# A change to a kernel

A Trainium2 kernel in raw Bass. Each change is traced through the code before it is run; then its result is given, and at the end why.

## The inputs

From the reference program:

~~~python
D_MODEL = 2048
BATCH = 1
SEQ = 256
DEPTH = 1
MLA_HEADS = 8
MLA_Q_RANK = 768
MLA_KV_RANK = 512
MLA_NOPE = 128
MLA_ROPE = 64
MLA_V = 128
ROPE_THETA = 10000.0
Q_BLOCK = 128
NSA_HEADS = 8
NSA_GROUPS = 2
NSA_HPG = NSA_HEADS // NSA_GROUPS
NSA_DK = 192
NSA_DV = 128
CMP_LEN = 32
CMP_STRIDE = 16
CMP_HIDDEN = 256
SLC_LEN = 64
SLC_TOPN = 16
WINDOW = 512
N_BRANCH = 3
NSA_Q_BLOCK = 64
REL_BUCKETS = 32
REL_MAX_DIST = 128
D_FF = 5632
EPS = 1e-6
MIX_WIDTH = MLA_HEADS * MLA_V + NSA_HEADS * NSA_DV
IN_SPLITS = (
    MLA_Q_RANK,
    MLA_KV_RANK,
    MLA_ROPE,
    NSA_HEADS * NSA_DK,
    N_BRANCH * NSA_GROUPS * NSA_DK,
    N_BRANCH * NSA_GROUPS * NSA_DV,
    NSA_HEADS * N_BRANCH,
)
D_IN = sum(IN_SPLITS)
kernel_name = 'hybrid_mla_nsa_macaron_adaln'
_drawn_inputs = setup_inputs
def setup_inputs(seed: int = 0) -> dict:
    key = jax.random.key(seed)
    keys = iter(jax.random.split(key, 40))
    L, D = DEPTH, D_MODEL
    def nrm(shape, s=1.0):
        return jax.random.normal(next(keys), shape, jnp.float32) * s
    def w(shape, fan_in, s=1.0):
        return nrm(shape, s * fan_in ** -0.5)
    def gain(shape):
        return 1.0 + nrm(shape, 0.02)
    return {
        'x': nrm((BATCH, SEQ, D)),
        'c': nrm((BATCH, D)),
        'w_ada': w((L, D, 9 * D), D, 0.5),
        'b_ada': nrm((L, 9 * D), 0.02),
        'norm_ffn1': gain((L, D)),
        'w1_gate': w((L, D, D_FF), D),
        'w1_up': w((L, D, D_FF), D),
        'w1_down': w((L, D_FF, D), D_FF),
        'norm_mix': gain((L, D)),
        'w_in': w((L, D, D_IN), D),
        'mla_q_norm': gain((L, MLA_Q_RANK)),
        'w_uq': w((L, MLA_Q_RANK, MLA_HEADS * (MLA_NOPE + MLA_ROPE)), MLA_Q_RANK),
        'mla_kv_norm': gain((L, MLA_KV_RANK)),
        'w_ukv': w((L, MLA_KV_RANK, MLA_HEADS * (MLA_NOPE + MLA_V)), MLA_KV_RANK),
        'pe_cmp_k': nrm((L, CMP_LEN, NSA_DK), 0.1),
        'w_cmp_k1': w((L, CMP_LEN * NSA_DK, CMP_HIDDEN), CMP_LEN * NSA_DK),
        'w_cmp_k2': w((L, CMP_HIDDEN, NSA_DK), CMP_HIDDEN),
        'pe_cmp_v': nrm((L, CMP_LEN, NSA_DV), 0.1),
        'w_cmp_v1': w((L, CMP_LEN * NSA_DV, CMP_HIDDEN), CMP_LEN * NSA_DV),
        'w_cmp_v2': w((L, CMP_HIDDEN, NSA_DV), CMP_HIDDEN),
        'rel_bias': nrm((REL_BUCKETS, NSA_HEADS), 0.1),
        'w_out': w((L, MIX_WIDTH, D), MIX_WIDTH),
        'norm_ffn2': gain((L, D)),
        'w2_gate': w((L, D, D_FF), D),
        'w2_up': w((L, D, D_FF), D),
        'w2_down': w((L, D_FF, D), D_FF),
        'norm_final': gain((D,)),
    }
def setup_inputs(seed=0):
    import zlib
    import numpy as np
    out = dict(_drawn_inputs(seed))
    spreads = {}
    factors = {'b_ada': 3.779,
     'norm_ffn1': 8.0,
     'norm_mix': 8.0,
     'mla_q_norm': 8.0,
     'mla_kv_norm': 8.0,
     'pe_cmp_k': 8.0,
     'w_cmp_k1': 3.644,
     'w_cmp_k2': 3.633,
     'pe_cmp_v': 40.092,
     'rel_bias': 24.502,
     'norm_ffn2': 23.001,
     'norm_final': 8.504}
    for name, (base, spread) in spreads.items():
        noise = np.random.default_rng([zlib.crc32(name.encode()), seed]).standard_normal(out[name].shape)
        drawn = base * np.exp(spread * noise) if base else spread * noise
        out[name] = __import__('jax').numpy.asarray(drawn.astype(out[name].dtype))
    for name, factor in factors.items():
        out[name] = (out[name] * factor).astype(out[name].dtype)
    return out
~~~

## The kernel

This version passes the check below. Parts that the changes do not touch are left out, as marked.

~~~python
from contextlib import ExitStack
import numpy as np
import concourse.bass as bass
from concourse import mybir
P = 128
F32 = mybir.dt.float32
F32R = mybir.dt.float32r
ALU = mybir.AluOpType
ACT = mybir.ActivationFunctionType
AX = mybir.AxisListType
D, SEQ, FF = 2048, 256, 5632
TT = SEQ // P
KD = D // P
KF = FF // P
CW = 512
Q_RANK, KV_RANK, ROPE, NOPE, VD = 768, 512, 64, 128, 128
HEADS = 8
DK = NOPE + ROPE
GROUPS, HPG = 2, 4
CMP_LEN, CMP_STRIDE, CMP_HID = 32, 16, 256
N_CMP = (SEQ - CMP_LEN) // CMP_STRIDE + 1
BUCKETS, MAX_DIST = 32, 128
EPS = 1e-6
SCALE = float(DK) ** -0.5
MASKED = -1e30
CMP_IN_REACH = [min(N_CMP, ((t + 1) * P - CMP_LEN) // CMP_STRIDE + 1) for t in range(TT)]
C_Q, C_KV, C_KR = 0, Q_RANK, Q_RANK + KV_RANK
C_NQ = C_KR + ROPE
C_NK = C_NQ + HEADS * DK
C_NV = C_NK + 3 * GROUPS * DK
C_NG = C_NV + 3 * GROUPS * VD
D_IN = C_NG + HEADS * 3
LAST_W = D_IN - (D_IN // CW) * CW
RING = 4
ADA_CHUNKS = 9 * D // CW
START_CHUNKS = 8
START_STEPS = 9
HALF = KD // 2
HALVES = 2 * START_CHUNKS
CMP_PANELS = 24
STAGES = {"gu0": (FF // CW, KD), "dn0": (D // CW, KF // 2), "win": (D_IN // CW + 1, KD // 2),
          "uq": (HEADS * DK // CW, Q_RANK // P // 2), "ukv": (HEADS * 2 * P // CW, KV_RANK // P // 2),
          "wout": (D // CW, KD // 2), "gu1": (FF // CW, KD), "dn1": (D // CW, KF // 2)}
def slot_of(stage, j, last):
    if stage in ("uq", "ukv"):
        return min(range(RING), key=lambda s: last[s])
    panels = STAGES[stage][1]
    whole = panels // RING * RING
    if panels == whole:
        return j % RING
    return j % RING if j < whole - RING else (j - whole + RING) % (RING - 1)
def count_panels():
    table, uses, last, n = {}, [0] * RING, [None] * RING, 0
    for stage, (units, panels) in STAGES.items():
        for u in range(units):
            for j in range(panels):
                s = slot_of(stage, j, last)
                uses[s] += 1
                table[stage, u, j] = (n, uses[s], last[s], s)
                last[s] = n
# ... lines 61 to 67 stand in the diff
             + [("win", u, [0]) for u in (1, 3, 5, 7)] + [("late", 0, [1]), ("late", 1, [0])]
             + [("gu1", u, [0]) for u in range(1, 5)])
    q = START_CHUNKS
    for stage, u, accs in where:
        of[stage, u] = [(q + e, a) for e, a in enumerate(accs)]
        q += len(accs)
    assert q == ADA_CHUNKS
    before, steps, uses, last, step = {}, {}, [0, 0], [None, None], 0
    for (stage, _), chunks in of.items():
        for q, a in chunks:
            if stage in ("start", "dn0"):
                before[q] = (uses[a], last[a], None if last[a] is None else steps[last[a]] + 1)
            else:
                before[q] = (uses[a], q - 1, step - KD + 1)
            uses[a] += 1
            last[a] = q
            steps[q] = step
            step += START_STEPS if stage == "start" else KD
    steps[ADA_CHUNKS] = step
    return of, before, steps
PANELS = count_panels()
ADA_OF, ADA_BEFORE, ADA_STEPS = count_chunks()
LATE = ADA_OF["late", 0][0][0]
class Unit:
    def __init__(self, stage, first, i=None, step=1, times=1):
        self.stage, self.first, self.i, self.step, self.times = stage, first, i, step, times
    def at(self, f):
        v = [f(self.first + r * self.step) for r in range(self.times)]
        if self.i is None or self.times == 1:
            return v[0]
        by = v[1] - v[0]
        assert all(b - a == by for a, b in zip(v, v[1:])), (self.stage, v)
        return self.i * by + v[0]
    def done(self, j):
        return self.at(lambda u: PANELS[self.stage, u, j][0] + 1)
    def slot(self, j):
        return PANELS[self.stage, self.first, j][3]
    def landed(self, j):
        return self.at(lambda u: 16 * PANELS[self.stage, u, j][1])
    def slot_free(self, j):
        if PANELS[self.stage, self.first, j][2] is None:
            return None
        return self.at(lambda u: PANELS[self.stage, u, j][2] + 1)
def units(eng, stage, first, last, step=1):
    times = (last - first) // step
    assert times * step == last - first
    with eng.Fori(0, times) as i:
        for e in range(step):
            yield Unit(stage, first + e, i, step, times)
def before(U):
    return Unit(U.stage, U.first - 1, U.i, U.step, U.times)
def part(U, ring, s):
    if U.stage == "win" and U.first == STAGES["win"][0] - 1:
        return ring[:, s, :].rearrange("p (k n) -> p k n", k=2)[:, :, 0:LAST_W]
    return ring[:, s, :]
def bucket_table():
    dist = SEQ - 1 - np.arange(384)
    n = np.maximum(dist, 0)
    exact = BUCKETS // 2
    nf = np.maximum(n, 1).astype(np.float32)
    large = exact + (np.log(nf / np.float32(exact)) / np.float32(np.log(MAX_DIST / exact))
                     * np.float32(BUCKETS - exact)).astype(np.int32)
    bucket = np.where(n < exact, n, np.minimum(large, BUCKETS - 1))
    table = np.zeros((BUCKETS + 1, 384), np.float32)
    table[bucket, np.arange(384)] = 1.0
    table[:, dist < 0] = 0.0
    table[BUCKETS, dist < 0] = MASKED
    return table
def rope_table():
    inv = np.float32(10000.0) ** (-np.arange(0, ROPE, 2, dtype=np.float32) / np.float32(ROPE))
    ang = np.arange(SEQ, dtype=np.float32)[:, None] * inv[None, :]
    both = np.stack([np.cos(ang), np.sin(ang)], 1).astype(np.float32)
    return np.ascontiguousarray(both.reshape(TT, P, 2, ROPE // 2).transpose(1, 0, 2, 3))
def decoder_layer(nc, x, c, w_ada, b_ada, norm_ffn1, w1_gate, w1_up, w1_down, norm_mix, w_in,
                  mla_q_norm, w_uq, mla_kv_norm, w_ukv, pe_cmp_k, w_cmp_k1, w_cmp_k2, pe_cmp_v,
                  w_cmp_v1, w_cmp_v2, rel_bias, w_out, norm_ffn2, w2_gate, w2_up, w2_down,
                  norm_final, out):
# ... lines 145 to 157 left out
    with ExitStack() as ctx:
# ... lines 159 to 170 left out
        VROWS = {"ffn1": 0, "mix": 16, "ffn2": 32, "q": 48, "kv": 54, "c": 58}
# ... lines 172 to 260 left out
        acc_turned, mod_done = sem("acc_turned"), sem("mod_done")
# ... lines 262 to 270 left out
        nrm = {n: {m: sem(f"{m}_{n}") for m in to_rstd + to_T} for n in ("ffn1", "mix", "ffn2", "mla")}
# ... lines 272 to 286 left out
        NORM_OF = {"gu0": "ffn1", "win": "mix", "gu1": "ffn2", "wout": "o"}
        ada_after = {"gu0": 4, "dn0": 4, "win": 0, "gu1": 4}
        NBANKS = {"ffn1": 1, "mix": 3, "ffn2": 2, "mla": 2, "o": 3}
# ... lines 290 to 292 left out
        SHIFT_OF = {"ffn1": 0, "mix": 3, "ffn2": 6}
        RSTD_USE = {"ffn1": 1, "mix": 2, "ffn2": 3}
# ... lines 295 to 300 left out
        def ada_use(q, p):
            return 2 * (q - START_CHUNKS) + p // RING + 1 + (CMP_PANELS // RING if q >= LATE else 0)
# ... lines 303 to 316 left out
        def _(sp):
# ... lines 318 to 369 left out
            for q in range(START_CHUNKS // 2):
# ... lines 371 to 438 left out
        def _(pool):
# ... lines 440 to 462 left out
            for r in range(KD // 2):
                round_lo("ffn1", r, (hT_hi, hT_lo), 2 * r)
# ... lines 465 to 478 left out
            pool.wait_ge(mod_done, LATE)
# ... lines 480 to 491 left out
        def _(pe):
# ... lines 493 to 511 left out
            def turn_ada(U, e):
# ... lines 513 to 515 left out
                if not (U.stage == "start" and U.first == 0):
                    pe.wait_ge(mod_done, q)
# ... lines 518 to 520 left out
            def start_half(i):
                q = i // 2
                if i == 0:
                    pe.wait_ge(silu_c_done, 2)
                if i % 2 == 0 and q >= 2:
                    pe.wait_ge(acc_step, START_STEPS * (q - 1))
                pe.wait_ge(half_landed[i % RING], 16 * (i // RING + 1))
                for kk in range(HALF):
                    k, g = i % 2 * HALF + kk, kk % 4
                    mm = pe.matmul(ps[32 * g:32 * g + 32, ROW_BANK[q % 2], :], silu_pad[:, k, :],
                                   ada_half[:, i % RING, kk * CW:(kk + 1) * CW], start=k < 4, stop=k >= KD - 4)
                mm.then_inc(half_used, 1)
            def turn_norm(n, r, src):
                nb = NBANKS[n]
                if r >= nb:
                    pe.wait_ge(nrm[n]["T_lo_done" if n == "o" else "tmp_done"], r - nb + 1)
                if n == "o" and r < HEADS // 2:
                    pe.wait_ge(A["o_done"], 2 * (NSA + 2 * r + 2))
                elif n == "o":
                    pe.wait_ge(A["cmp_o"], 2 * r + 2)
                for kk in range(2):
                    for t in range(TT):
                        dst = ps[:, T_BANK + r % nb, (kk * TT + t) * P:(kk * TT + t + 1) * P]
                        mm = pe.transpose(dst, src(2 * r + kk, t), ident[:, :])
                mm.then_inc(nrm[n]["turned"], 1)
            def x_tile(k, t):
                return x_sb[:, t, k * P:(k + 1) * P]
            def spread_rstd(n, bank):
                pe.wait_ge(nrm[n]["xn_done"], 1)
                for t in range(TT):
                    mm = pe.matmul(ps[:, bank, t * P:(t + 1) * P], ones[:, :], diag_r[:, t, :], start=True, stop=True)
                mm.then_inc(rstd_mm, 1)
            def rounds_ahead(n, r, src=x_tile):
                ahead = r + NBANKS[n] - 1
                if r >= 1 and ahead < KD // 2:
                    turn_norm(n, ahead, src)
            def turn_products(f, U):
                pe.wait_ge(gu[f]["prod_done"], U.at(lambda u: 2 * u + 2))
                for b in range(2):
                    for kk in range(2):
                        for t in range(TT):
                            mm = pe.transpose(ps[:, T_BANK + b, (kk * TT + t) * P:(kk * TT + t + 1) * P],
                                              act_sg[:, t, (2 * b + kk) * P:(2 * b + kk + 1) * P], ident[:, :])
                    mm.then_inc(gu[f]["prod_turned"], 1)
            def gate_up_unit(f, U, fresh):
                prev = None if U.first == 0 else before(U)
                for j in range(KD):
                    if fresh:
                        r = j // 2
                        if j % 2 == 0:
                            rounds_ahead(NORM_OF[U.stage], r)
                            pe.wait_ge(nrm[NORM_OF[U.stage]]["T_lo_done"], r + 1)
                    elif j == 0:
                        pe.wait_ge(gu[f]["silu_done"], U.at(lambda u: 2 * u))
                    elif j == 1:
                        pe.wait_ge(gu[f]["prod_done"], U.at(lambda u: 2 * u))
                    panel(U, j, (hT_hi, hT_lo), j // 2 * 2, 2 * (j % 2), j < 2, j >= KD - 2)
                    if j == 13 and (U.stage, U.first) in ADA_OF:
                        turn_ada(U, 0)
                    if not fresh and j == 1:
                        turn_products(f, prev)
            def gate_broadcast(f, c):
                pe.wait_ge(gat[f]["diag_done"], c + 1)
                if c > 0:
                    pe.wait_ge(gat[f]["gate_b_done"], c)
                pe.matmul(ps[:, MISC_BANK, :], ones[:, :], norm_tmp[:, c % 2, :], start=True, stop=True).then_inc(gat[f]["gate_mm"], 1)
            def down_unit(f, U):
                stage, L = U.stage, STAGES[U.stage][1]
                done = res[stage]["bank_read"]
                for j in range(L):
                    if j == L - 2 and U.first == 0:
                        pe.wait_ge(gu[f]["actT_lo_done"], 2 * (FF // CW))
                    def tile_ready(t):
                        if j == 0 and U.first > 0:
                            pe.wait_ge(done, U.at(lambda u: 2 * (u - 1) + t + 1))
                        elif j == 0:
                            pe.wait_ge(gu[f]["silu_done"], 2 * (FF // CW))
                    panel(U, j, (act_hi, act_lo), 2 * j, 0, j == 0, j == L - 1, tile_ready=tile_ready)
                    if j == 20 and f == 0:
                        turn_ada(U, 1)
                    if j == 1 and U.first == 0:
                        turn_products(f, Unit(f"gu{f}", FF // CW - 1))
                    if j == 14 and f == 0:
                        turn_ada(U, 0)
                    if U.first == 0 and j in (8, 10, 12, 14):
                        gate_broadcast(2 * f, (j - 8) // 2)
            pe.wait_ge(const_landed, 16 * 10)
            pe.transpose(ps[:, MISC_BANK, 0:NV], v_rows[:, :], ident[0:NV, 0:NV]).then_inc(v_turned, 1)
            def turn_start(q):
                turn_ada(Unit("start", q), 0)
            def first_panel(j):
                if j % 2 == 0:
                    pe.wait_ge(nrm["ffn1"]["T_lo_done"], j // 2 + 1)
                panel(Unit("gu0", 0), j, (hT_hi, hT_lo), j // 2 * 2, 2 * (j % 2), j < 2, j >= KD - 2)
            start_half(0)
            start_half(1)
            pe.wait_ge(rel_rep_set, 1)
            for h in range(HEADS + 1):
                if h >= 4:
                    pe.wait_ge(rev_done, h - 3)
                pe.matmul(ps[:, h % 4, 0:384], rel_rep[:, h, :], bucket_sb[:, :], start=True, stop=True)\
# ... lines 622 to 647 stand in the diff
            def first_rounds(n, src, added=None):
                for r in range(NBANKS[n]):
                    if added is not None:
                        pe.wait_ge(added, 2 * (r // 2) + 2)
                    turn_norm(n, r, src)
                    if r == 0 and n in RSTD_USE:
                        spread_rstd(n, MISC_BANK)
            for U in units(pe, "gu0", 1, FF // CW):
                gate_up_unit(0, U, False)
            down_unit(0, Unit("dn0", 0))
            for U in units(pe, "dn0", 1, D // CW):
                down_unit(0, U)
            def project_in(U, width=CW):
                L = STAGES["win"][1]
                for j in range(L):
                    def tile_ready(t):
                        if j == 0 and U.first > 0:
                            pe.wait_ge(copied["win"], U.at(lambda u: 2 * (u - 1) + t + 1))
                        elif j == 0:
                            pe.wait_ge(res["dn0"]["bank_read"], 2 * (D // CW))
                    if U.first == 0:
                        rounds_ahead("mix", j)
                        pe.wait_ge(nrm["mix"]["T_lo_done"], j + 1)
                    panel(U, j, (hT_hi, hT_lo), 2 * j, 0, j == 0, j == L - 1, width, tile_ready)
                    if j == 0 and U.first > 0 and U.first % 2 == 0:
                        turn_ada(before(U), 0)
            pe.wait_ge(mod_done, ADA_OF["win", 1][0][0])
            first_rounds("mix", x_tile, res["dn0"]["x_added"])
            project_in(Unit("win", 0))
            for U in units(pe, "win", 1, STAGES["win"][0] - 1, 2):
                project_in(U)
            def turn_keys(r):
                for i in range(2):
                    for t in range(TT):
                        k0 = C_NK + (2 * r + i) * DK
                        cols = slice(i * SEQ + t * P, i * SEQ + (t + 1) * P)
                        pe.transpose(ps[:, KEY_BANK[r], cols], proj[:, t, k0:k0 + P], ident[:, :])
                        mm = pe.transpose(ps[0:ROPE, KEY_BANK[r] + 1, cols], proj[:, t, k0 + P:k0 + DK], ident[:, :])
                mm.then_inc(A["k_turned"], 1)
            id32 = ident[0:CMP_LEN, 0:CMP_LEN]
            pe.transpose(ps[:, MISC_BANK, 0:32], pe_sb[:, 0:P], id32)
            pe.transpose(ps[0:ROPE, MISC_BANK, 32:64], pe_sb[:, P:DK], id32)
            pe.transpose(ps[:, MISC_BANK, 64:96], pe_sb[:, DK:DK + VD], id32).then_inc(A["pe_turned"], 1)
            pe.wait_ge(copied["win"], 2 * ((C_NV - 1) // CW + 1))
            pe.wait_ge(nrm["mix"]["tmp_done"], KD // 2)
            turn_keys(0)
            turn_keys(1)
            project_in(Unit("win", STAGES["win"][0] - 1), LAST_W)
            pe.wait_ge(A["kT_copied"], 2)
            pe.wait_ge(A["kT64_copied"], 2)
            turn_keys(2)
            pe.wait_ge(copied["win"], 2 * ((C_NV + GROUPS * VD - 1) // CW + 1))
            for g in range(GROUPS):
                for t in range(TT):
                    mm = pe.transpose(ps[:, 2, g * SEQ + t * P:g * SEQ + (t + 1) * P],
                                      proj[:, t, C_NV + g * VD:C_NV + (g + 1) * VD], ident[:, :])
            mm.then_inc(A["v_turned_c"], 1)
            pe.wait_ge(mod_done, LATE)
            pe.wait_ge(A["cmp_pads_set"], 3)
            for m in range(CMP_PANELS):
                which, l0 = m // 8, m % 8 * 4
                if m % 8 == 0:
                    pe.wait_ge(A["kpe_done"], (4, 8, 12)[which])
                pe.wait_ge(ada_landed[m % RING], 16 * (2 * (LATE - START_CHUNKS) + m // RING + 1))
                blocks, rows = ((kpe128, P), (kpe64, ROPE), (vpe, P))[which]
                for l in range(4):
                    mm = pe.matmul(ps[32 * l:32 * l + 32, 6 + which // 2, 0:CMP_HID], blocks[:, l0 + l, :],
                                   ada_raw[0:rows, m % RING, l * CMP_HID:(l + 1) * CMP_HID],
                                   start=m in (0, 16), stop=m in (15, 23))
                mm.then_inc(A["cw_used"], 1)
                if m % 3 == 2 and m >= 8 and m < 23:
                    r = (m - 8) // 3
                    if r == 0:
                        pe.wait_ge(A["kT_copied"], 3)
                        pe.wait_ge(A["kT64_copied"], 3)
                        pe.wait_ge(nrm["mla"]["xn_done"], 4)
                    c0 = C_Q if r < 3 else C_KV - 6 * P
                    turn_norm("mla", r, lambda k, t: proj[:, t, c0 + k * P:c0 + (k + 1) * P])
# ... lines 726 to 836 left out
            def turn_p(u):
# ... lines 838 to 840 left out
                elif u == 0:
                    pe.wait_ge(mod_done, LATE + 1)
# ... lines 843 to 886 left out
                if 0 <= s - 2 < last:
                    turn_p(s - 2)
                if s == last + 1:
                    cmp_times_v(0)
                if 0 <= s - 3 < last:
                    times_v(s - 3)
            def o_tile(k, t):
                return (o_mla if k < HEADS else o_nsa)[:, t, k % HEADS * VD:(k % HEADS + 1) * VD]
            def project_out(U):
                L = STAGES["wout"][1]
                for j in range(L):
                    def tile_ready(t):
                        if j == 0 and U.first > 0:
                            pe.wait_ge(res["wout"]["bank_read"], U.at(lambda u: 2 * (u - 1) + t + 1))
                        elif j == 0:
                            pe.wait_ge(A["o_done"], 2 * last)
                    if U.first == 0:
                        rounds_ahead("o", j, o_tile)
                        pe.wait_ge(nrm["o"]["T_lo_done"], j + 1)
                        if 2 <= j <= 5:
                            gate_broadcast(1, j - 2)
                    panel(U, j, (hT_hi, hT_lo), 2 * j, 0, j == 0, j == L - 1, CW, tile_ready)
                    if U.first == 0 and j == 0:
                        cmp_times_v(1)
                    if U.first == 0 and j == 6:
                        turn_ada(Unit("late", 1), 0)
            pe.wait_ge(A["pT_copied"], last)
            first_rounds("o", o_tile)
            project_out(Unit("wout", 0))
            for U in units(pe, "wout", 1, STAGES["wout"][0]):
                project_out(U)
            first_rounds("ffn2", x_tile, res["wout"]["x_added"])
            pe.wait_ge(res["wout"]["bank_read"], 2 * (D // CW))
            gate_up_unit(1, Unit("gu1", 0), True)
            for a, b in ((1, 5), (5, FF // CW)):
                for U in units(pe, "gu1", a, b):
                    gate_up_unit(1, U, False)
            down_unit(1, Unit("dn1", 0))
            for U in units(pe, "dn1", 1, D // CW):
                down_unit(1, U)
        @block.scalar
        def _(act):
            def hi(U, j):
                s = U.slot(j)
                act.wait_ge(raw_landed[s], U.landed(j))
                free = U.slot_free(j)
                if free is not None:
                    act.wait_ge(mm_done, free)
                act.activation(part(U, w_hi, s), part(U, raw, s), ACT.Copy).then_inc(hi_done, 1)
            def silu(f, U):
                act.wait_ge(mm_done, U.done(KD - 2))
                for t in range(TT):
                    act.activation(act_sg[:, t, :], ps[:, t, :], ACT.Silu).then_inc(gu[f]["silu_done"], 1)
            def actT(f, U):
                for b in range(2):
                    act.wait_ge(gu[f]["prod_turned"], U.at(lambda u: 2 * u + b + 1))
                    at = U.at(lambda u: (4 * u + 2 * b) * SEQ)
                    act.activation(act_hi[:, :, :].rearrange("p k n -> p (k n)")[:, bass.ds(at, CW)],
                                   ps[:, T_BANK + b, :], ACT.Copy).then_inc(gu[f]["actT_hi_done"], 1)
            def load_root_table():
                act.activation(stat[:, 5, 3:4], ones[:, 0:1], ACT.Sqrt)
            def root(n, w):
                act.wait_ge(nrm[n]["mean"], 1)
                act.activation(stat[:, 2, 0:w], stat[:, 1, 0:w], ACT.Sqrt).then_inc(nrm[n]["root"], 1)
            def x_squares(n, added, U):
                c0 = U.at(lambda u: u * CW)
                for t in range(TT):
                    if added is not None:
                        act.wait_ge(added, U.at(lambda u: 2 * u + t + 1))
                    act.activation(norm_tmp[:, t, :], x_sb[:, t, bass.ds(c0, CW)], ACT.Square,
                                   accum_out=x_sq[:, t, bass.ds(U.at(lambda u: u), 1)]).then_inc(nrm[n]["squares"], 1)
                act.wait_ge(nrm[n]["squares"], U.at(lambda u: 2 * u + 2))
            def round_hi(n, r, T, k):
                if n == "o":
                    act.wait_ge(nrm[n]["turned"], r + 1)
                    src = ps[:, T_BANK + r % NBANKS[n], :]
                else:
# ... lines 964 to 969 stand in the diff
                    ins.then_inc(shifted, 1)
                    act.wait_ge(shifted, r + 1)
                if n in ("mix", "ffn2"):
                    for kk in range(2):
                        ins = act.activation(T[:, k + kk, :], src[:, kk * SEQ:(kk + 1) * SEQ], ACT.Identity,
                                             bias=shift_col(n, k + kk))
                else:
                    ins = act.activation(T[:, k:k + 2, :].rearrange("p k n -> p (k n)"), src, ACT.Copy)
                ins.then_inc(nrm[n]["T_hi_done"], 1)
            def copy_rstd(n, bank):
                act.wait_ge(rstd_mm, RSTD_USE[n])
                act.activation(rstd_b[:, :], ps[:, bank, 0:SEQ], ACT.Copy).then_inc(rstd_b_done, 1)
            def gate_copy(f, c, dst, factor):
                act.wait_ge(gat[f]["gate_mm"], c + 1)
                act.activation(dst[:, c * CW:(c + 1) * CW], ps[:, MISC_BANK, :], ACT.Copy, scale=factor)\
                   .then_inc(gat[f]["gate_b_done"], 1)
            def copy_out(stage, U, dst, bank, width=CW):
                at = U.at(lambda u: u * CW)
                for t in range(TT):
                    wait_products(act, U, t)
                    act.activation(dst[:, t, bass.ds(at, width)], ps[:, bank + t, 0:width], ACT.Copy)\
                       .then_inc(copied[stage], 1)
            dma = act.dma_start
            dma(ident[:, :], ident_c).then_inc(const_landed, 16)
            for name, v in (("ffn1", norm_ffn1), ("mix", norm_mix), ("ffn2", norm_ffn2), ("q", mla_q_norm),
                            ("kv", mla_kv_norm), ("c", c)):
                n = v.shape[1] // P
                dma(v_rows[VROWS[name]:VROWS[name] + n, :], v[0].rearrange("(k p) -> k p", p=P))\
                    .then_inc(const_landed, 16)
            dma(bucket_sb[:, :], bucket_c).then_inc(const_landed, 16)
            dma(pe_sb[:, 0:DK], pe_cmp_k[0]).then_inc(const_landed, 16)
            dma(pe_sb[:, DK:DK + VD], pe_cmp_v[0]).then_inc(const_landed, 16)
            act.wait_ge(rel_set, 2)
            dma(rel_sb[0:BUCKETS, 0:HEADS], rel_bias).then_inc(rel_landed, 16)
            dma(x_sb[:, :, :], x_t).then_inc(x_landed, 16)
            act.wait_ge(v_done, 1)
            act.activation(silu_c[:, :], v_cols[:, VROWS["c"]:NV], ACT.Silu).then_inc(silu_c_done, 1)
            act.wait_ge(silu_pad_set, 1)
            act.activation(silu_pad[:, :, 0], v_cols[:, VROWS["c"]:NV], ACT.Silu).then_inc(silu_c_done, 1)
            def fresh_unit(n, U, per, added, last_chunk):
                hi(U, 0)
                hi(U, 1)
                load_root_table()
                x_squares(n, added, last_chunk)
                root(n, TT)
                copy_rstd(n, MISC_BANK)
                round_hi(n, 0, hT_hi, 0)
                round_hi(n, 1, hT_hi, 2)
                for j in range(2, STAGES[U.stage][1]):
                    hi(U, j)
                    if j % per == 0 and j // per >= 2:
                        round_hi(n, j // per, hT_hi, j // per * 2)
            def gate_up_unit(f, U):
                for j in range(KD):
                    hi(U, j)
                    if j == 1:
                        silu(f, before(U))
                    if j == 3:
                        actT(f, before(U))
            def down_unit(f, U):
                for j in range(STAGES[U.stage][1]):
                    hi(U, j)
                    if U.first == 0:
                        if j == 1:
                            silu(f, Unit(f"gu{f}", FF // CW - 1))
                        if j == 3:
                            actT(f, Unit(f"gu{f}", FF // CW - 1))
                        if j in (10, 12, 14, 16):
                            gate_copy(2 * f, (j - 10) // 2, gate_b, 0.5)
                    elif j == 3:
                        x_squares(("mix", "final")[f], res[U.stage]["x_added"], before(U))
            act.wait_ge(ones_set, 1)
            load_root_table()
            act.wait_ge(x_landed, 16)
            for u in range(D // CW):
                x_squares("ffn1", None, Unit("dn0", u))
            for h in range(HEADS + 1):
                act.wait_ge(rev_mm, h + 1)
                act.activation(rev_b[:, h, :], ps[:, h % 4, 0:384], ACT.Copy, scale=1.0 / SCALE).then_inc(rev_done, 1)
            root("ffn1", TT)
            copy_rstd("ffn1", T_BANK)
            for j in range(0, KD, 4):
                hi(Unit("gu0", 0), j)
                round_hi("ffn1", j // 2, hT_hi, j)
                hi(Unit("gu0", 0), j + 1)
                round_hi("ffn1", j // 2 + 1, hT_hi, j + 2)
# ... lines 1056 to 1177 left out
        def _(dve):
# ... lines 1179 to 1205 left out
            def add_start(q):
                a = q % 2
                dve.wait_ge(half_used, 2 * q + 2)
                dve.wait_ge(b_landed[a], 16 * (ADA_BEFORE[q][0] + 1))
                if ADA_BEFORE[q][1] is not None:
                    dve.wait_ge(acc_turned, ADA_BEFORE[q][1] + 1)
                dve.tensor_tensor(acc[:, a, :], ps[:, ROW_BANK[a], :], b_row[:, a, :], ALU.add)\
                   .then_inc(acc_step, START_STEPS)
            def sum_ada(U, e):
# ... lines 1215 to 1217 left out
                dve.tensor_reduce(mod_cols[:, bass.ds(col * 4, 4)],
                                  ps[:, ADA_BANK, :].rearrange("p (b n) -> p b n", b=4), AX.X, ALU.add)\
                   .then_inc(mod_done, 1)
# ... lines 1221 to 1238 left out
                for t in range(TT):
                    ins = dve.tensor_scalar(diag_r[:, t, :], ident[:, :], stat[:, 5, t:t + 1], None, ALU.mult)
                ins.then_inc(nrm[n]["xn_done"], 1)
            def make_scale(n, seg, mods):
                dve.wait_ge(mod_done, mods)
                g0 = VROWS[n]
                then_wait(dve.scalar_tensor_tensor(scale_cols[:, :], mod_cols[:, seg * KD:(seg + 1) * KD], 1.0,
                                                   v_cols[:, g0:g0 + KD], ALU.add, ALU.mult))
            def round_tmp(n, r):
                dve.wait_ge(nrm[n]["turned"], r + 1)
                if r >= 2:
                    dve.wait_ge(nrm[n]["T_lo_done"], r - 1)
                if r == 0 and n in RSTD_USE:
                    dve.wait_ge(rstd_b_done, RSTD_USE[n])
                for kk in range(2):
                    k = 2 * r + kk
                    dst, src = (a[:, kk * SEQ:(kk + 1) * SEQ]
                                for a in (norm_tmp[:, r % 2, :], ps[:, T_BANK + r % NBANKS[n], :]))
                    if n == "mla":
                        ins = dve.tensor_scalar(dst, src, v_cols[:, VROWS["q"] + k:VROWS["q"] + k + 1], None, ALU.mult)
                    else:
                        ins = dve.scalar_tensor_tensor(dst, src, scale_cols[:, k:k + 1], rstd_b[:, :], ALU.mult, ALU.mult)
                ins.then_inc(nrm[n]["tmp_done"], 1)
            def round_lo(n, r):
                dve.wait_ge(nrm[n]["T_hi_done"], r + 1)
                for kk in range(2):
                    k = 2 * r + kk
                    ins = dve.scalar_tensor_tensor(hT_lo[:, k, :], norm_tmp[:, r % 2, kk * SEQ:(kk + 1) * SEQ],
                                                   shift_col(n, k), hT_hi[:, k, :].bitcast(F32), ALU.add, ALU.subtract)
                ins.then_inc(nrm[n]["T_lo_done"], 1)
            def o_lo(r):
                dve.wait_ge(nrm["o"]["T_hi_done"], r + 1)
                dve.tensor_tensor(hT_lo[:, 2 * r:2 * r + 2, :].rearrange("p k n -> p (k n)"),
                                  ps[:, T_BANK + r % NBANKS["o"], :],
                                  hT_hi[:, 2 * r:2 * r + 2, :].rearrange("p k n -> p (k n)").bitcast(F32), ALU.subtract)\
                   .then_inc(nrm["o"]["T_lo_done"], 1)
            def product(f, U):
                dve.wait_ge(mm_done, U.done(KD - 1))
                for t in range(TT):
                    dve.wait_ge(gu[f]["silu_done"], U.at(lambda u: 2 * u + t + 1))
                    dve.tensor_tensor(act_sg[:, t, :], act_sg[:, t, :], ps[:, 2 + t, :], ALU.mult)\
                       .then_inc(gu[f]["prod_done"], 1)
            def actT_low(f, U):
                flat = [a[:, :, :].rearrange("p k n -> p (k n)") for a in (act_hi, act_lo)]
                for b in range(2):
                    dve.wait_ge(gu[f]["actT_hi_done"], U.at(lambda u: 2 * u + b + 1))
                    at = U.at(lambda u: (4 * u + 2 * b) * SEQ)
                    dve.tensor_tensor(flat[1][:, bass.ds(at, CW)], ps[:, T_BANK + b, :],
                                      flat[0][:, bass.ds(at, CW)].bitcast(F32), ALU.subtract)\
                       .then_inc(gu[f]["actT_lo_done"], 1)
            def residual(U, gate):
                s = res[U.stage]
                at = U.at(lambda u: u * CW)
                for t in range(TT):
                    wait_products(dve, U, t)
                    dve.tensor_tensor(act_sg[:, t, :], ps[:, t, :], gate[:, bass.ds(at, CW)], ALU.mult)\
                       .then_inc(s["bank_read"], 1)
                    dve.wait_ge(s["bank_read"], U.at(lambda u: 2 * u + t + 1))
                    xs = x_sb[:, t, bass.ds(at, CW)]
                    dve.tensor_tensor(xs, xs, act_sg[:, t, :], ALU.add).then_inc(s["x_added"], 1)
                dve.wait_ge(s["x_added"], U.at(lambda u: 2 * u + 2))
            def gate_diag(f, c, seg):
                if c >= 2:
                    dve.wait_ge(gat[f]["gate_mm"], c - 1)
                for b in range(4):
                    col = seg * KD + 4 * c + b
                    ins = dve.tensor_scalar(norm_tmp[:, c % 2, b * P:(b + 1) * P], ident[:, :],
                                            mod_cols[:, col:col + 1], None, ALU.mult)
                ins.then_inc(gat[f]["diag_done"], 1)
            dve.memset(rel_sb[:, :], 0.0).then_inc(rel_set, 1)
            dve.wait_ge(rel_set, 1)
            dve.memset(rel_sb[BUCKETS:BUCKETS + 1, :], 1.0).then_inc(rel_set, 1)
            dve.wait_ge(v_turned, 1)
            dve.tensor_copy(v_cols[:, :], ps[:, MISC_BANK, 0:NV]).then_inc(v_done, 1)
            dve.wait_ge(silu_c_done, 1)
            def sum_start(q):
                sum_ada(Unit("start", q), 0)
# ... lines 1316 to 1322 stand in the diff
            def first_lo(*panels):
                for j in panels:
                    lo(Unit("gu0", 0), j)
            add_start(0)
# ... lines 1327 to 1341 stand in the diff
                prev()
                norm_x(n)
                lo(U, 0)
                for r in range(2):
                    round_tmp(n, r)
                round_lo(n, 0)
                lo(U, 1)
                round_lo(n, 1)
                for j in range(2, STAGES[U.stage][1]):
                    if j % per == 0 and j // per >= 2:
                        round_tmp(n, j // per)
                    lo(U, j)
                    if j % per == 0 and j // per >= 2:
                        round_lo(n, j // per)
                    if U.stage == "gu0":
                        ada_between(U, j)
            def ada_between(U, j):
                if (U.stage, U.first) not in ADA_OF:
                    return
                p = j - ada_after[U.stage]
                if 0 <= p < 8 * len(ADA_OF[U.stage, U.first]):
                    add_ada(U, p // 8, p % 8)
                if U.stage in ("gu0", "gu1") and j == KD - 1:
                    sum_ada(U, 0)
                if U.stage == "dn0" and j in (17, 21):
                    sum_ada(U, int(j == 21))
            def gate_up_unit(f, U):
                for j in range(KD):
                    lo(U, j)
                    if j == 1:
                        product(f, before(U))
                    if j == 3:
                        actT_low(f, before(U))
                    ada_between(U, j)
            def down_unit(f, U):
                L = STAGES[U.stage][1]
                for j in range(L):
                    lo(U, j)
                    if j == 1:
                        if U.first == 0:
                            product(f, Unit(f"gu{f}", FF // CW - 1))
                        else:
                            residual(before(U), gate_b)
                    if j == 3:
                        if U.first == 0:
                            actT_low(f, Unit(f"gu{f}", FF // CW - 1))
                    if U.first == 0 and j in (6, 8, 10, 12):
                        gate_diag(2 * f, (j - 6) // 2, 2 + 6 * f)
                    ada_between(U, j)
            for U in units(dve, "gu0", 1, 6):
                gate_up_unit(0, U)
            dve.wait_ge(rev_stored, 16)
            for U in units(dve, "gu0", 6, FF // CW):
                gate_up_unit(0, U)
            down_unit(0, Unit("dn0", 0))
            for U in units(dve, "dn0", 1, D // CW):
                down_unit(0, U)
            fresh_unit(Unit("win", 0), "mix", 4, 20, 1,
                       lambda: residual(Unit("dn0", D // CW - 1), gate_b))
            for U in units(dve, "win", 1, STAGES["win"][0] - 1, 2):
                for j in range(8):
                    lo(U, j)
                    ada_between(U, j)
                    if j == 3 and U.first % 2 == 0:
                        sum_ada(before(U), 0)
            U = Unit("win", STAGES["win"][0] - 1)
            for j in range(8):
                lo(U, j)
            def copy_rope_keys(r):
                dve.wait_ge(A["k_turned"], r + 1)
                dve.tensor_copy(kT64[0:ROPE, 2 * r:2 * r + 2, :].rearrange("p k n -> p (k n)"), ps[0:ROPE, KEY_BANK[r] + 1, :])\
                   .then_inc(A["kT64_copied"], 1)
            def add_position(i, rows, dst, src):
                for g in range(GROUPS):
                    for a in range(2):
                        ls = slice(16 * a, 16 * a + 16)
                        blocks = src(g)[:, 16 * a:16 * a + 16 * N_CMP].rearrange("p (n b) -> p b n", b=16)
# ... lines 1419 to 1620 left out
~~~

## The check

Each version is built for the chip and then run in the instruction-level simulator with its race detector on. The run must end, and the outputs must be finite and agree with the reference within bounds. A version can fail by a data race, a semaphore race, a deadlock, NaN or inf, wrong values, a read of memory that it has not written, or a refusal by the build. The simulator fills memory that was never written with NaN and refuses most reads of bytes that still belong to an earlier tile. The race detector takes semaphore waits and drains, with what follows from them, as order. Queue order serves between TensorE's matmuls and transposes, except in the row-tile case below; on another engine it does not order a compute instruction's write after an earlier compute instruction's read, whatever the distance. It also counts as data races, when nothing orders them, two engines on one PSUM bank and 32-partition quadrant, reads included; two matmuls from different row tiles of one tiling mode into one bank and quadrant; and two Pool instructions in which different Q7 cores both read or both write the same 16 partitions, the cores being counted from each operand's start partition. A wait on an engine's compute instruction covers its earlier compute instructions. Most reads of SBUF or PSUM bytes last written under another tensor's name are refused, padding included.

## Change 1, to the kernel above

~~~diff
--- before.py
+++ after.py
@@ -61,7 +61,7 @@
                 n += 1
     return table
 def ada_column(q):
-    return q % 2 * (START_CHUNKS // 2) + q // 2 if q < START_CHUNKS else q
+    return (1 - q % 2) * (START_CHUNKS // 2) + q // 2 if q < START_CHUNKS else q
 def count_chunks():
     of = {("start", u): [(u, u % 2)] for u in range(START_CHUNKS)}
     where = ([("gu0", u, [0]) for u in range(1, STAGES["gu0"][0])] + [("dn0", u, [0, 1]) for u in range(4)]
@@ -622,26 +622,27 @@
                     .then_inc(rev_mm, 1)
             start_half(2)
             turn_start(0)
-            start_half(3)
             pe.wait_ge(ones_set, 1)
             pe.wait_ge(rev_done, HEADS + 1)
             spread_rstd("ffn1", T_BANK)
             pe.wait_ge(rstd_b_done, 1)
+            turn_norm("ffn1", 0, x_tile)
+            start_half(3)
             for i in range(START_CHUNKS // 2):
                 more = 4 * i + 4 < HALVES
-                turn_norm("ffn1", 2 * i, x_tile)
                 turn_start(2 * i + 1)
+                turn_norm("ffn1", 2 * i + 1, x_tile)
+                first_panel(4 * i)
                 if more:
                     start_half(4 * i + 4)
-                turn_norm("ffn1", 2 * i + 1, x_tile)
+                first_panel(4 * i + 1)
                 if more:
                     start_half(4 * i + 5)
-                first_panel(4 * i)
-                first_panel(4 * i + 1)
+                first_panel(4 * i + 2)
                 if more:
+                    turn_start(2 * i + 2)
+                    turn_norm("ffn1", 2 * i + 2, x_tile)
                     start_half(4 * i + 6)
-                    turn_start(2 * i + 2)
-                first_panel(4 * i + 2)
                 first_panel(4 * i + 3)
                 if more:
                     start_half(4 * i + 7)
@@ -964,6 +965,7 @@
                     act.wait_ge(nrm[n]["tmp_done"], r + 1)
                     src = norm_tmp[:, r % 2, :]
                 if n == "ffn1":
+                    act.wait_ge(mod_done, r // 2 * 2 + 2)
                     for kk in range(2):
                         at = src[:, kk * SEQ:(kk + 1) * SEQ]
                         ins = act.activation(at, at, ACT.Identity, bias=shift_col(n, k + kk))
@@ -1316,7 +1318,7 @@
             def first_features(i):
                 cols = slice(4 * i, 4 * i + 4)
                 g0 = VROWS["ffn1"]
-                dve.wait_ge(mod_done, 2 * i + 2)
+                dve.wait_ge(mod_done, 2 * i + 1)
                 then_wait(dve.scalar_tensor_tensor(scale_cols[:, cols], mod_cols[:, KD + 4 * i:KD + 4 * i + 4], 1.0,
                                                    v_cols[:, g0 + 4 * i:g0 + 4 * i + 4], ALU.add, ALU.mult))
                 round_tmp("ffn1", 2 * i)
@@ -1327,15 +1329,16 @@
             add_start(1)
             sum_start(0)
             norm_x("ffn1")
+            first_features(0)
             for i in range(START_CHUNKS // 2):
                 sum_start(2 * i + 1)
-                first_features(i)
                 first_lo(4 * i)
                 round_tmp("ffn1", 2 * i + 1)
                 first_lo(4 * i + 1, 4 * i + 2, 4 * i + 3)
                 if i + 1 < START_CHUNKS // 2:
                     add_start(2 * i + 2)
                     sum_start(2 * i + 2)
+                    first_features(i + 1)
                     add_start(2 * i + 3)
             def fresh_unit(U, n, scale, mods, per, prev):
                 make_scale(n, scale, mods)
~~~

### Trace

1. The hunks, in order.
 - `ada_column`: even start chunks now map to 4 + q//2 and odd ones to q//2. This touches the `mod_cols` columns.
 - PE: `start_half(3)` moves below `spread_rstd`, the wait on `rstd_b_done` and `turn_norm("ffn1", 0)`. The loop interleaves turns, halves and panels differently. Touched are ROW_BANK, T_BANK, ADA_BANK, `half_used`, `turned` and `mod_done`.
 - ACT `round_hi`: adds a wait on `mod_done` for r//2*2+2.
 - DVE `first_features`: the wait falls from 2i+2 to 2i+1.
 - DVE: `first_features(0)` goes before the loop, and `first_features(i + 1)` goes after `sum_start(2 * i + 2)`.

2. Column map. For q = 0, 1, 2, 7 the new columns are 4, 0, 5, 3. Multiplied by four, they start at 16, 0, 20, 12. `first_features(i)` reads `mod_cols[:, KD + 4*i : KD + 4*i + 4]`, which starts at 16 for i=0 and 20 for i=1. Those come from chunks 0 and 2, so chunk 2i supplies scale and chunk 2i+1 supplies shift. The SP loads from line 318 are left out, so whether they follow `ada_column` cannot be read here.

3. Does the lower wait expose unwritten scale columns? `mod_done` ≥ 2i+1 covers chunks 0 to 2i, including scale chunk 2i. For i=0 the value is 1 after `sum_start(0)`, and for i=3 it is 7 after `sum_start(6)`. The scale read is covered.

4. Shift read. `shift_col("ffn1", k)` for r=0 needs chunk 1. The added wait is 0//2*2+2 = 2; for r=2 it is 4, and for r=7 it is 8. Every value covers chunk 2(r//2)+1. Pool's `round_lo` reads the same shift only after `T_hi_done`, which follows that ACT wait, so this read is ordered as well.

5. PE start-up, with values.
 - `start_half(0)` and `start_half(1)` bring `half_used` to 2.
 - After the nine rev matmuls, `start_half(2)` brings it to 3.
 - `turn_start(0)` needs the sum of chunk 0.
 - The next waits are `ones_set` and `rev_done` ≥ 9. Then `spread_rstd("ffn1", T_BANK)` begins with `pe.wait_ge(nrm[n]["xn_done"], 1)`.
 - `start_half(3)`, whose `mm.then_inc(half_used, 1)` would make 4, now stands behind that wait, behind `rstd_b_done` and behind `turn_norm`.

6. Who supplies `xn_done` = 1? The DVE order is `add_start(0)`, `add_start(1)`, `sum_start(0)`, `norm_x("ffn1")`.
 - `add_start(0)` waits for `half_used` ≥ 2 and gets it.
 - `add_start(1)` executes `dve.wait_ge(half_used, 2 * q + 2)`, which is 4. Only 3 has been reached.
 - `norm_x` lies behind that wait, and the printed producer of `xn_done` is `ins.then_inc(nrm[n]["xn_done"], 1)` in the DVE code that builds `diag_r`.

7. Could another engine break the cycle? The printed `half_used` increment belongs to `start_half`, on PE. ACT's `copy_rstd("ffn1", T_BANK)` waits for `rstd_mm`, which comes after `xn_done`, so ACT cannot help. Pool's `round_lo` sits after `T_hi_done`, also downstream. The Trainium skill's architecture page gives each engine its own instruction stream, synchronized only through semaphores; nothing lets PE run `start_half(3)` past its own wait. The loop is closed: PE holds half 3 until `norm_x`, and DVE holds `norm_x` until half 3. Before the change `start_half(3)` stood before `spread_rstd`, so 4 arrived.

8. Remaining loop, had start-up passed.
 - At i=0, `turn_norm(1)` waits for `tmp_done` ≥ 1, supplied by `first_features(0)`.
 - `start_half(4)` needs `acc_step` ≥ 9 and `start_half(6)` needs 18. `add_start(0)` and `add_start(1)` supply these.
 - `add_start(2)` needs `half_used` 6, from halves 4 and 5 behind panels 0 and 1. DVE's `first_lo` for those panels is already past.
 - `turn_norm(2)` waits for `tmp_done` 2, issued before `add_start(2)`.
 - `add_start(3)` needs 8. Half 7 follows `first_panel(3)`, whose low part DVE made earlier.
 - At i=3 no halves are issued and `turn_start(7)` meets `add_start(7)`. No second cycle appears.

9. T_BANK reuse. `turn_norm(0)` overwrites the rstd spread after `rstd_b_done` ≥ 1, so the ACT read has completed. That access is ordered.

10. Weighing. The column map depends partly on unseen loads, but no output is reached in any case. The cycle of steps 5 to 7 holds on every schedule and comes in start-up: PE at `xn_done` ≥ 1, DVE at `half_used` ≥ 4 with the value at 3. The forecast is a deadlock.

Verdict before the run: it deadlocks (chance of passing: 3 in 100).

### Result

The version deadlocked.

~~~text
DeadlockException: Deadlock detected!
simulate(): machine quiescent with 55 timeline(s) still parked — deadlock:
  core 0 I-1738: parked on SemWait { wait: SyncWait { sync_type: semaphore, id: 147, ant_name: Some("T_hi_done_ffn1"), wait_mode: sem_ge_imm, wait_value: Some(1), wait_reg: None }, receive_overhead_ns: 35 }
  core 0 I-1882: parked on SemWait { wait: SyncWait { sync_type: semaphore, id: 144, ant_name: Some("xn_done_ffn1"), wait_mode: sem_ge_imm, wait_value: Some(1), wait_reg: None }, receive_overhead_ns: 29 }
[cut]
~~~

## Trying a fix

Steps 5 to 7 found this fault. I-1882, parked on `xn_done_ffn1` ≥ 1, matches PE's wait in `spread_rstd`; I-1738, on `T_hi_done_ffn1` ≥ 1, is downstream. The message is cut before any `half_used` line. `add_start(1)` must follow `first_features(0)`, as `add_start(2 * i + 3)` does in the loop.

~~~diff
--- before.py
+++ after.py
@@ -1327,8 +1327,8 @@
                     lo(Unit("gu0", 0), j)
             add_start(0)
-            add_start(1)
             sum_start(0)
             norm_x("ffn1")
             first_features(0)
+            add_start(1)
             for i in range(START_CHUNKS // 2):
                 sum_start(2 * i + 1)
~~~

DVE now reaches `norm_x` with `half_used` at 3, so PE can pass `spread_rstd` and the first `turn_norm` and issue `start_half(3)`, which gives `add_start(1)` its 4. Before that, `start_half(4)` needs only `acc_step` 9, and `turn_start(1)` follows the new place. The remaining risks are the left-out SP order and whether the column loads follow `ada_column`; the first failure would have hidden either. A pass is likely. Chance of passing: 85 in 100.

The patched version passed the check.

The run confirms that the deadlock is gone in the simulator (not run on a chip). The patch cures it. The only thing it gives up is the early place of `add_start(1)`. "must follow `first_features(0)`" is too strong: behind `norm_x` is enough, or `start_half(3)` could return above `spread_rstd`. "Before that, `start_half(4)` needs only `acc_step` 9" is false: `start_half(4)` comes after `start_half(3)`, not before it; it also waits on `half_landed`, and stands behind `turn_start(1)`, `turn_norm("ffn1", 1)` and `first_panel(0)`.

## Why change 1 failed

Two engines deadlock when each stands at a wait whose increment lies behind the other's wait. The rule comes from the code's waits, with the skill's statement that engines run their own streams and synchronize only through semaphores. Before the change, `start_half(3)` above `spread_rstd` fed `add_start(1)` in time. A chip would hang as well (not run).

The trace in hindsight. The forecast was right. Steps 5 to 7 decided it, and the patched version cuts the cycle that they named.

One sentence of step 4 does not hold: it says that Pool's `round_lo` reads the same shift. Pool's definition is left out, and for "ffn1" the printed ACT code has already added the shift to `norm_tmp` in place before it makes the high part, so a second addition on Pool would give a wrong low part. The sentence carries over the DVE `round_lo`, and the forecast does not rest on it.

Step 2 left the SP loads open because they are left out. The deadlock alone says nothing of them, but the patched version keeps the new `ada_column` and passes, so in the simulator they agree with it. That pass likewise supports steps 3 and 9, the ACT wait of step 4 and step 8's finding of no second cycle, though no run tested these hunks alone.

To carry over. When work on one engine is moved below a wait, list each consumer of its semaphore on the other engines, recount the value that the semaphore has without the moved work, and check that no consumer that needs more than this value stands ahead of the instruction that satisfies that wait. `add_start(0)` stands ahead of `norm_x` without harm, since it needs only 2.
